# A change to a kernel

A Trainium2 kernel in raw Bass. Each change is traced through the code before it is run; then its result is given, and at the end why.

## The inputs

From the reference program:

~~~python
D_MODEL = 1024
BATCH = 1
SEQ = 512
DEPTH = 2
CHUNK = 64
D_MIX = D_MODEL
HEAD_DIM = 64
N_Q_HEADS = 8
N_KV_HEADS = 2
GQA_GROUP = N_Q_HEADS // N_KV_HEADS
D_ATTN = N_Q_HEADS * HEAD_DIM
D_KV = N_KV_HEADS * HEAD_DIM
WINDOW = 128
WINDOW_CHUNKS = WINDOW // CHUNK
ROPE_THETA = 10000.0
D_LRU = D_MIX - D_ATTN
LRU_BLOCKS = 8
LRU_BLOCK_DIM = D_LRU // LRU_BLOCKS
LRU_CONV_WIDTH = 4
LRU_C = 8.0
D_IN_PROJ = D_ATTN + 2 * D_KV + 2 * D_LRU
D_FF = 3 * D_MODEL
FFN_CONV_WIDTH = 3
N_MOD = 6
NORM_EPS = 1e-6
MASK_VALUE = -1e30
kernel_name = "hybrid_swa_sink_rglru_convffn_sandwich_adaln"
~~~

The reference program's inputs, by name, type and shape:

~~~text
x: float32 [1, 512, 1024]
c: float32 [1, 1024]
positions: int32 [1, 512]
ada_w: float32 [2, 1024, 6144]
ada_b: float32 [2, 6144]
mix_pre_g: float32 [2, 1024]
mix_post_g: float32 [2, 1024]
w_in: float32 [2, 1024, 1792]
attn_sinks: float32 [2, 8]
lru_conv_w: float32 [2, 4, 512]
lru_conv_b: float32 [2, 512]
lru_w_a: float32 [2, 8, 64, 64]
lru_b_a: float32 [2, 512]
lru_w_x: float32 [2, 8, 64, 64]
lru_b_x: float32 [2, 512]
lru_lambda: float32 [2, 512]
grp_g_attn: float32 [2, 512]
grp_g_lru: float32 [2, 512]
w_out: float32 [2, 1024, 1024]
ffn_pre_g: float32 [2, 1024]
ffn_post_g: float32 [2, 1024]
ffn_w_up: float32 [2, 1024, 6144]
ffn_conv_w: float32 [2, 3, 6144]
ffn_conv_b: float32 [2, 6144]
ffn_w_down: float32 [2, 3072, 1024]
~~~

## The kernel

This version passes the check below. Parts that the changes do not touch are left out, as marked.

~~~python
import numpy as np
import concourse.bass as bass
from concourse import mybir
from contextlib import ExitStack
P = 128
DEPTH, SEQ, D = 2, 512, 1024
CHUNK, HD, NQ, NKV = 64, 64, 8, 2
D_ATTN, D_LRU = 512, 512
DFF = 3072
EPS = 1e-6
MASK = -1e30
THETA = 10000.0
KT = D // P
AT, LT = D_ATTN // P, D_LRU // P
QT = SEQ // P
PAIRS = DFF // P
# ... lines 17 to 22 left out
NMOD = 6
CONVW = 4
FCONV = 3
HEADS = [j + half * AT for j in range(AT) for half in range(2)]
COLS = {}
# ... lines 28 to 32 left out
    COLS[_name] = _at
    _at += _n
NPAR = _at
TWO_PI = 6.283185307179586
def _parts(value, bits, n):
    out = []
    for i in range(n):
        if i == n - 1:
            out.append(float(np.float32(value)))
        else:
            q = 2.0 ** (np.floor(np.log2(value)) - bits + 1)
            part = float(np.floor(value / q) * q)
# ... lines 45 to 49 left out
COARSE = 1024.0
class Tally:
    def __init__(self, sem):
        self.sem, self.n, self.marks = sem, 0, 0
    def mark(self, instruction):
        instruction.then_inc(self.sem, 1)
        self.n = self.n + 1
        self.marks += 1
GRP = 6
UG = 4
SLOTS_W = 6
PE_SHIFT = (1, 3, 5, 7)
# ... lines 62 to 66 left out
def build(nc, A):
    fp32, fp32r, i32 = mybir.dt.float32, mybir.dt.float32r, mybir.dt.int32
    ALU, ACT, AX = mybir.AluOpType, mybir.ActivationFunctionType, mybir.AxisListType
    ctx = ExitStack()
    with ctx:
# ... lines 72 to 81 left out
        def sem(name):
            return ctx.enter_context(nc.semaphore(name))
# ... lines 84 to 87 left out
        I = sb("I", [P, 4, SEQ])
        adaw = sb("adaw", [P, 2, D])
        stage = at("stage", [P, 2 * KT, D], stage_at)
# ... lines 91 to 93 left out
        hH = sb("hH", [P, KT, SEQ], fp32r)
        hL = sb("hL", [P, KT, SEQ], fp32r)
        raw_at = top[0]
        raw = sb("raw", [P, SLOTS_W * KT * P])
        wL = at("wL", [P, SLOTS_W * KT * P], raw_at, fp32r)
        wH = sb("wH", [P, SLOTS_W * KT * P], fp32r)
        csb = sb("csb", [P, D])
        par = sb("par", [P, DEPTH, NPAR])
        mod = sb("mod", [P, DEPTH * NMOD, KT])
        fac = sb("fac", [P, DEPTH, 4, KT])
        gw = sb("gw", [P, 2 * LT, P])
        ones = sb("ones", [P, P])
        ident = sb("ident", [P, P])
# ... lines 107 to 109 left out
        scr = sb("scr", [P, 2 * SEQ])
        work = sb("work", [P, 2 * SEQ])
        cosT = sb("cosT", [P, SEQ])
        sinT = sb("sinT", [P, SEQ])
        sq = sb("sq", [P, SEQ])
        ssqv = sb("ssqv", [P, CHUNK + SEQ])
        ssq = ssqv[:, 0:SEQ]
# ... lines 117 to 119 left out
        sp1 = sb("sp1", [P, DEPTH, LT])
        sp2 = sb("sp2", [P, DEPTH, LT])
        sp3 = sb("sp3", [P, DEPTH, LT])
        assert top[0] <= nc.sbuf_usable_end, top[0]
# ... lines 124 to 131 stand in the diff
            return R[:, j % 4, :]
        vwf = vw[:, :, :].rearrange("p a b -> p (a b)")
        vT = ssqv[:, :]
        Rf = R[:, :, :].rearrange("p a b -> p (a b)")
        scores = [work[:, :], adaw[:, 0, :]]
# ... lines 137 to 143 stand in the diff
                     Rf[:, 0:D], Rf[:, D:2 * D]]
        def slot(n):
            return n % SLOTS_W
        def raw_of(n):
            return raw[:, slot(n) * KT * P:(slot(n) + 1) * KT * P]
        def low_of(n):
            return wL[:, slot(n) * KT * P:(slot(n) + 1) * KT * P]
        def high_of(n):
            return wH[:, slot(n) * KT * P:(slot(n) + 1) * KT * P]
        def landed(n):
            return w_in[slot(n)], n // SLOTS_W * 16
        def slab_of(t, kt):
            return t[:, kt * SLAB:(kt + 1) * SLAB]
# ... lines 157 to 171 left out
        eps = tiny[:, 56:57]
        sign = tiny[:, 57:58]
        freq = tiny[:, 58:59]
        sd8 = tiny[:, 48:56]
        rs8 = tiny[:, 88:96]
# ... lines 177 to 179 left out
        gain1 = tiny[:, 96:104]
# ... lines 181 to 183 left out
        ysd, xsum = tiny[:, 120:124], tiny[:, 124:128]
# ... lines 185 to 192 left out
        slab_hi, slab_lo, group_kt = sem("slab_hi"), sem("slab_lo"), sem("group_kt")
# ... lines 194 to 196 left out
        stage_in = [sem(f"stage_in{i}") for i in range(2 * KT)]
# ... lines 198 to 200 left out
        csil_ready, csil_mm, csb_ready = sem("csil_ready"), sem("csil_mm"), sem("csb_ready")
        shift_mm, shift_ready = sem("shift_mm"), sem("shift_ready")
        early_in, params_in, gw_in = sem("early_in"), sem("params_in"), sem("gw_in")
        x_in = [sem(f"x_in{i}") for i in range(4)]
# ... lines 205 to 216 stand in the diff
        t_hi, t_lo = sem("t_hi"), sem("t_lo")
        tmp_ready, hi_ready, lo_ready = sem("tmp_ready"), sem("hi_ready"), sem("lo_ready")
        scan_done = sem("scan_done")
# ... lines 220 to 222 left out
        v_copied, g_copied = sem("v_copied"), sem("g_copied")
# ... lines 224 to 236 left out
        IN_, UP_ = range(2)
# ... lines 238 to 246 left out
        def tile_of(t):
            return slice(t * P, (t + 1) * P)
        def x_tile(t, fh=None):
            return x[:, t * D:(t + 1) * D] if fh is None else x[:, t * D + fh * SEQ:t * D + (fh + 1) * SEQ]
# ... lines 251 to 287 left out
        def two_heads(two, w):
            first = two * 2 * SEQ + w * P
            return y[:, first:first + P]
        def turned(j, n, h):
            first = j // 2 * 2 * SEQ + h * SEQ + j % 2 * CHUNK
# ... lines 293 to 341 left out
            return ada_used, UNIT0 + u - 2 * KT + 1
        @block.sync
        def _(sp):
# ... lines 345 to 360 stand in the diff
            def refill(n):
                if n < 2 * GRP:
                    sp.wait_ge(*[(group_kt, 2), (group_kt, 3), (group_kt, 4), (group_kt, 6),
                                 (chunk_done, GRP), (chunk_done, GRP)][slot(n)])
                else:
                    sp.wait_ge(chunk_done, n - SLOTS_W + 1)
                load(n)
            def early_fill(i):
                sp.dma_start(early_slots[i], A["ada"][EARLY[i]]).then_inc(unit_in[i], 16)
            sp.wait_ge(ada_used, 2)
            early_fill(0)
            early_fill(1)
            sp.wait_ge(ada_used, 5)
            early_fill(4)
            early_fill(5)
            refill(GRP)
            refill(GRP + 1)
            sp.wait_ge(ada_used, 9)
            sp.wait_ge(shift_mm, 3)
            early_fill(6)
            early_fill(7)
            sp.wait_ge(ada_used, 11)
            sp.wait_ge(shift_mm, 4)
            early_fill(2)
# ... lines 385 to 393 stand in the diff
                for fh in range(FH):
                    sp.wait_ge(x_upd, tile_no(DEPTH - 1, 1, 0) + 2 * t + fh)
                    sp.dma_start(A["out"][tile_of(t), fh * SEQ:(fh + 1) * SEQ], x_tile(t, fh)).then_inc(stored, 16)
            sp.wait_ge(stored, 16 * QT * FH)
        @block.gpsimd
        def _(pool):
            made = 0
            def const(tile, value):
                nonlocal made
                nc.gpsimd.memset(tile, value).then_inc(consts, 1)
                made += 1
                pool.wait_ge(consts, made)
# ... lines 406 to 411 left out
            nc.gpsimd.affine_select(out=ident[:, :], in_=ident[:, :], compare_op=ALU.not_equal, fill=1.0,
                                    base=0, pattern=[[-1, P]], channel_multiplier=1).then_inc(consts, 1)
            GTT, GTS = nc.gpsimd.tensor_tensor, nc.gpsimd.tensor_scalar
            W = Tally(pool_self)
            def link(ins):
                W.mark(ins)
                pool.wait_ge(pool_self, W.n)
            pool.wait_ge(sp_recip, 1)
            lam = par[:, :, COLS["lam"]:COLS["lam"] + LT]
# ... lines 421 to 436 left out
            def ada_fill(u):
                nc.gpsimd.dma_start(ada_slots[unit_slot(u)], A["ada"][u]).then_inc(ada_in[unit_slot(u)], 16)
# ... lines 439 to 453 left out
        def _(act):
            S = Tally(act_self)
            def self_wait():
                act.wait_ge(act_self, S.n)
            def split_step(n):
                if n >= DEPTH * NCH:
                    return
                act.wait_ge(*landed(n))
                nc.scalar.activation(high_of(n), raw_of(n), ACT.Copy).then_inc(w_hi, 1)
# ... lines 463 to 469 stand in the diff
                act.wait_ge(fac_ready, row + 1)
                with nc.allow_non_contiguous_dma(reason="a column of factors becomes a row"):
                    act.dma_start(A["grow"][row].rearrange("(k p) -> p k", p=P),
                                  fac[:, row // 2, 1 + 2 * (row % 2), :]).then_inc(g_out, 16)
            def gate_read(row):
                act.wait_ge(g_out, 16 * [1, 2, 4, 4][row])
                act.dma_start(gate_row.rearrange("p a b -> p (a b)"),
                              A["grow"][row:row + 1, :].broadcast_to([P, D])).then_inc(g_in, 16)
            def y_square(l, k, fh, t):
# ... lines 479 to 481 left out
                else:
                    act.wait_ge(y_read, read_no(l, DOWN2, fh, t))
# ... lines 484 to 486 left out
                nc.scalar.activation(sqo[t % 2], src, ACT.Square,
                                     accum_out=ysum[fh][:, t:t + 1]).then_inc(y_sq, 1)
            def y_root(l, k, t):
                act.wait_ge(y_sum, tile_no(l, k, t))
                if k == 0:
                    nc.scalar.activation(ysd[:, t:t + 1], ysum[0][:, t:t + 1], ACT.Sqrt, scale=1.0 / D).then_inc(y_sd, 1)
                else:
                    nc.scalar.activation(ysd[:, t:t + 1], ysum[0][:, t:t + 1], ACT.Sqrt, bias=eps,
                                         scale=1.0 / D).then_inc(y_sd, 1)
            def x_root(l, k, t):
# ... lines 497 to 499 left out
                nc.scalar.activation(xsd[:, t:t + 1], xsum[:, t:t + 1], ACT.Sqrt, bias=eps,
                                     scale=1.0 / D).then_inc(x_sd, 1)
            def x_scaled(l, k, t):
                act.wait_ge(x_rs, tile_no(l, k, t))
                nc.scalar.activation(y_tile(t), x_tile(t), ACT.Copy, scale=xrs[:, t:t + 1]).then_inc(x_hat, 1)
            def tmp_lower(l, k, t):
# ... lines 506 to 508 left out
                for kt in range(KT // 2):
                    last = nc.scalar.activation(y_tile(t)[:, kt * P:(kt + 1) * P], bank(6)[:, kt * P:(kt + 1) * P],
                                                ACT.Identity, bias=shifts[:, kt:kt + 1], scale=gains[:, kt:kt + 1])
                last.then_inc(tmp_a, 1)
            def hi_part(l, k, t, part):
                act.wait_ge(tmp_d if part else tmp_a, tile_no(l, k, t))
                nc.scalar.activation(hH[:, 4 * part:4 * part + 4, tile_of(t)],
                                     y_tile(t, part).rearrange("p (k q) -> p k q", k=4), ACT.Copy).then_inc(t_hi, 1)
            act.wait_ge(consts, 2)
# ... lines 518 to 536 stand in the diff
                self_wait()
                S.mark(nc.scalar.activation(sinT[:, :], sinT[:, :], ACT.Sin, scale=sign))
                S.mark(nc.scalar.activation(cosT[:, :], cosT[:, :], ACT.Square))
                self_wait()
                nc.scalar.activation(cosT[:, :], cosT[:, :], ACT.Identity, bias=ones[:, 0:1],
                                     scale=-2.0).then_inc(rope_ready, 1)
# ... lines 543 to 554 stand in the diff
                    cols = slice(0, 2 * HALF)
                else:
                    cols = slice(0, HALF)
                act.wait_ge(*pair_done(l, IN_, h, i))
                if rope_no(l, h, i) > 2:
                    act.wait_ge(rope_done, rope_no(l, h, i) - 2)
                if i == 2:
                    if h == 0:
                        act.wait_ge(v_pad, l + 1)
                    nc.scalar.activation(vT[:, CHUNK + h * HALF:CHUNK + (h + 1) * HALF],
                                         pair_bank(IN_, h, i)[:, HALF:2 * HALF], ACT.Copy).then_inc(v_copied, 1)
# ... lines 566 to 621 left out
            for l in range(DEPTH):
                B = l * NCH
                par_l = par[:, l, :]
                def x_bias(j):
                    act.wait_ge(chunk_done, B + FIRST_X + j + 1)
                    nc.scalar.activation(xc[:, j, :], bank(in_bank(FIRST_X + j)), ACT.Identity, bias=pcol(l, "lcb", j),
                                         scale=pcol(l, "lcw", (CONVW - 1) * LT + j)).then_inc(x_base, 1)
# ... lines 629 to 645 left out
                def gate_tanhs(j):
# ... lines 647 to 651 left out
                    for b in range(2):
                        rows, other = block_rows(b), block_rows(1 - b)
                        last = nc.scalar.activation(I[rows, j, :], bank(bx)[other, :], ACT.Tanh,
                                                    bias=bias2[rows, l, LT + j:LT + j + 1], scale=0.5)
                    last.then_inc(gates_done, 1)
                def decays(j):
# ... lines 658 to 661 left out
                    nc.scalar.activation(R[:, j, :], R[:, j, :], ACT.Tanh, bias=half_log,
                                         scale=half_log).then_inc(aT_ready, 1)
# ... lines 664 to 869 left out
                for g in range(GROUPS):
                    for c in range(UG if g == 0 else 0, 2 * KT):
# ... lines 872 to 881 left out
                        nc.scalar.activation(
                            R[:, c % 4, :], bank(up_bank(u)), ACT.Identity,
                            bias=par_l[:, COLS["fcb"] + col:COLS["fcb"] + col + 1],
                            scale=pcol(l, "fcw", 2 * 2 * PAIRS + col)).then_inc(f_base, 1)
# ... lines 886 to 919 left out
        def _(dve):
            V = Tally(dve_self)
            TT, TS, STT = nc.vector.tensor_tensor, nc.vector.tensor_scalar, nc.vector.scalar_tensor_tensor
            def self_wait():
                dve.wait_ge(dve_self, V.n)
            def link(ins):
                V.mark(ins)
                self_wait()
# ... lines 928 to 933 left out
            def dot_unit(tile, seg, kt):
                nonlocal used
                STT(out=tile, in0=tile, scalar=1.0, in1=csb[:, :], op0=ALU.mult, op1=ALU.mult,
                    accum_out=mod[:, seg, kt:kt + 1]).then_inc(ada_used, 1)
                used += 1
# ... lines 939 to 953 left out
            def factors(l, which):
                seg, gain = [(1, "mix_pre"), (2, "mix_post"), (4, "ffn_pre"), (5, "ffn_post")][which]
# ... lines 956 to 959 left out
                else:
                    TT(fac[:, l, which, :], m, g, ALU.mult).then_inc(fac_ready, 1)
            def y_evict(l, stage, fh, t):
                dve.wait_ge(*y_done(l, stage, fh, t))
                acc, dst = tm_bank(stage, fh, t), y_tile(t, fh)
                if stage == DOWN0:
                    nc.vector.tensor_copy(dst, acc).then_inc(y_read, 1)
                else:
                    TT(dst, acc, dst, ALU.add).then_inc(y_read, 1)
            def y_gate(l, k, fh, t):
                dve.wait_ge(g_in, 16 * (2 * l + k + 1))
                if k == 0:
                    dve.wait_ge(y_sq, sum_no(l, k, fh, t))
                    TT(gated_y(k, t, fh), tm_bank(OUT_, fh, t), gate_row[:, fh, :], ALU.mult).then_inc(y_read, 1)
                else:
                    dve.wait_ge(y_read, read_no(l, DOWN2, fh, t))
                    V.mark(TT(gated_y(k, t, fh), y_tile(t, fh), gate_row[:, fh, :], ALU.mult))
            def y_total(l, k, t):
                dve.wait_ge(y_sq, sum_no(l, k, 1, t))
                col = slice(t, t + 1)
                if k == 0:
                    STT(out=ysum[0][:, col], in0=ysum[0][:, col], scalar=eps_a[:, col], in1=ysum[1][:, col],
                        op0=ALU.add, op1=ALU.add).then_inc(y_sum, 1)
                else:
                    TT(ysum[0][:, col], ysum[0][:, col], ysum[1][:, col], ALU.add).then_inc(y_sum, 1)
            def x_update(l, k, t):
                dve.wait_ge(y_sd, tile_no(l, k, t))
                rs = ysd[:, t:t + 1]
# ... lines 988 to 995 stand in the diff
                        op0=ALU.mult, op1=ALU.add).then_inc(x_upd, 1)
            def x_recip(l, k, t):
                dve.wait_ge(x_sd, tile_no(l, k, t))
                nc.vector.reciprocal(xrs[:, t:t + 1], xsd[:, t:t + 1]).then_inc(x_rs, 1)
            def tmp_upper(l, k, t):
                gains = fac[:, l, 2, :] if k == 0 else fac[:, l + 1, 0, :]
                shifts = mod[:, l * NMOD + 3, :] if k == 0 else mod[:, (l + 1) * NMOD, :]
                dve.wait_ge(tr_done, part_no(l, k, t, 1))
                for kt in range(KT // 2, KT):
                    last = TS(y_tile(t)[:, kt * P:(kt + 1) * P], bank(7)[:, (kt - 4) * P:(kt - 3) * P],
                              gains[:, kt:kt + 1], shifts[:, kt:kt + 1], ALU.mult, ALU.add)
                last.then_inc(tmp_d, 1)
            def lo_part(l, k, t, part):
                dve.wait_ge(t_hi, part_no(l, k, t, part))
                dst = slice(4 * part, 4 * part + 4)
                TT(hL[:, dst, tile_of(t)], y_tile(t, part).rearrange("p (k q) -> p k q", k=4),
                   hi_of(hL)[:, dst, tile_of(t)], ALU.subtract).then_inc(t_lo, 1)
            def hi_of(dst):
                return (hH if dst is hL else mH)[:, :, :].bitcast(fp32)
            dve.wait_ge(early_in, 48)
            dve.wait_ge(c_exp, 1)
            link(TS(ctmp, ctmp, 1.0, None, ALU.add))
# ... lines 1018 to 1076 stand in the diff
                cols = slice(0, wide * HALF)
                r = rope_no(l, h, i)
                t1 = [scr[:, SEQ:SEQ + wide * HALF], R[:, 3, 0:wide * HALF]][r % 2]
                t2 = swaps[r % 2][:, cols]
# ... lines 1081 to 1083 left out
                V.mark(TT(both(t1), both(pair_bank(IN_, h, i)[:, cols]), turn(cosT), ALU.mult))
                link(TT(both(t2), both(t2), turn(sinT), ALU.mult))
                if i == 0:
                    TT(kd[:, CHUNK + h * HALF:CHUNK + (h + 1) * HALF], t1[:, 0:HALF], t2[:, 0:HALF], ALU.add)
                    windows = lambda t: t[:, HALF:].rearrange("p (w q) -> p w q", w=4)
                    TT(turned(0, 1, h), windows(t1), windows(t2), ALU.add).then_inc(rope_done, 1)
                elif i == 1:
                    windows = lambda t: t.rearrange("p (j w q) -> p j w q", j=2, w=4)
                    TT(turned(1, 2, h), windows(t1), windows(t2), ALU.add).then_inc(rope_done, 1)
                else:
                    windows = lambda t: t.rearrange("p (w q) -> p w q", w=4)
                    TT(turned(3, 1, h), windows(t1), windows(t2), ALU.add).then_inc(rope_done, 1)
# ... lines 1096 to 1155 left out
            for l in range(DEPTH):
# ... lines 1157 to 1207 left out
                def drive(j):
                    dve.wait_ge(root_ready, l + 1)
                    dve.wait_ge(gated_ready, l * LT + j + 1)
                    TT(I[:, j, :], I[:, j, :], R[:, j, :], ALU.mult).then_inc(drive_ready, 1)
# ... lines 1212 to 1215 left out
                def product(j):
                    if j < LT - 1:
                        dve.wait_ge(gelu_ready, l + 1)
                    else:
                        dve.wait_ge(g_copied, (l + 1) * LT)
                    dve.wait_ge(scan_done, l * LT + j + 1)
                    TT(yt(AT + j), yt(AT + j), xc[:, j, :], ALU.mult).then_inc(l_ready, 1)
# ... lines 1223 to 1229 left out
                def attn_fold(t):
                    dve.wait_ge(o_squared, l * QT + t + 1)
                    link(TT(sqo[t][:, 0:2 * P], sqo[t][:, 0:2 * P], sqo[t][:, 2 * P:4 * P], ALU.add))
                    TT(sqo[t][:, 0:P], sqo[t][:, 0:P], sqo[t][:, P:2 * P], ALU.add).then_inc(o_folded, 1)
                def lru_fold(j):
                    dve.wait_ge(lsq_ready, l * LT + j + 1)
                    ins = TT(I[:, 0, :], I[:, 0, :], I[:, j, :], ALU.add)
                    if j == 1:
                        link(ins)
# ... lines 1239 to 1250 stand in the diff
                    dve.wait_ge(lru_hi, lru_no(l, j))
                    TT(mL[:, AT + j, :], yt(AT + j), mH[:, AT + j, :].bitcast(fp32), ALU.subtract).then_inc(lru_lo, 1)
                O0 = B + NPROJ
# ... lines 1254 to 1533 left out
        def _(pe):
            def mm(out, a, b, start, stop, **kw):
                return nc.tensor.matmul(out, a, b, start=start, stop=stop, **kw)
# ... lines 1537 to 1556 left out
            def half_products(acc, n, h, hi_, lo_, kts, opens, closes, ready=None):
                for kt in kts:
                    a, al = block_pair(n, kt)
                    first = opens and kt == kts[0]
                    final = closes and kt == KT - 1
                    if ready:
                        hi_sem, hi_value, lo_sem, lo_value = ready(kt)
                        pe.wait_ge(hi_sem, hi_value)
                        pair_mm(acc, a, hi_[:, kt, part_of(h)], first, False)
                        pair_mm(acc, al, hi_[:, kt, part_of(h)], False, False)
                        pe.wait_ge(lo_sem, lo_value)
                        last = pair_mm(acc, a, lo_[:, kt, part_of(h)], False, final)
                        continue
                    pair_mm(acc, a, hi_[:, kt, part_of(h)], first, False)
                    pair_mm(acc, a, lo_[:, kt, part_of(h)], False, False)
                    last = pair_mm(acc, al, hi_[:, kt, part_of(h)], False, final)
                return last
            def pair_acc(stage, h, c):
                return pair_bank(stage, h, c // 2)[:, (c % 2) * HALF:(c % 2 + 1) * HALF]
            def finish(last, h, c):
                if h:
# ... lines 1578 to 1592 stand in the diff
                    for c in range(GRP):
                        a, al = block_pair(c, kt)
# ... lines 1595 to 1609 stand in the diff
                for h in range(2):
                    for i in range(pairs):
                        for kt in range(KT):
                            if i == 0 and kt % 4 == 0:
                                pe.wait_ge(t_hi, part_no(l, k, 2 * h + 1, kt // 4))
                                pe.wait_ge(t_lo, part_no(l, k, 2 * h + 1, kt // 4))
                            for c in (2 * i, 2 * i + 1):
                                if h == 0 and kt == 0:
                                    pe.wait_ge(*low_done(n0 + c))
                                last = half_products(pair_acc(stage, h, c), n0 + c, h, hH, hL, [kt],
# ... lines 1620 to 1658 left out
            def late_tiles(l, stage, k):
# ... lines 1660 to 1666 left out
                pe.wait_ge(y_read, read_no(l, stage, 0, 1))
# ... lines 1668 to 1674 left out
            def last_down(l, ready):
                lower, upper = range(KT // 2), range(KT // 2, KT)
                for kt in range(KT):
                    if kt % 2 == 0:
                        weights_of(l, DOWN2, 0, kt // 2)
                    for t in (0, 1):
                        if kt == 0:
                            pe.wait_ge(y_read, read_no(l, DOWN1, 1, t))
# ... lines 1683 to 1697 left out
            def pair_passes(l, stage, fh, ready=None):
                for pair in range(2):
                    for kt in range(KT):
                        for t in (2 * pair, 2 * pair + 1):
                            if pair == 0 and kt % 2 == 0 and t == 0:
                                pe.wait_ge(*low_done(l * NCH + tm_first(stage) + KP * fh + kt // 2))
# ... lines 1704 to 1718 stand in the diff
            def shift_sums(kt):
                pe.wait_ge(stage_in[2 * kt + 1], 16)
                for k in range(KT):
                    last = mm(bank(7)[:, 8 + kt:9 + kt], stage[:, 2 * kt + 1, k * P:(k + 1) * P], csil[:, k:k + 1],
                              k == 0, k == KT - 1)
                last.then_inc(shift_mm, 1)
            pe.wait_ge(consts, NCONST)
            pe.wait_ge(nil_ready, 1)
            pe.wait_ge(csil_ready, 1)
            for kt in range(KT):
                last = mm(bank(6, 2)[:, kt * P:(kt + 1) * P], csil[:, kt:kt + 1].broadcast_to([P, P]), ident[:, :],
                          True, True)
            last.then_inc(csil_mm, 1)
            for h in range(2):
# ... lines 1733 to 1741 stand in the diff
                    ba, bx = GATE_BANKS
                    pe.wait_ge(taps_done, l * LT + j + 1)
                    if j == 0:
                        pe.wait_ge(gw_in, 16 * (l + 1))
# ... lines 1746 to 1753 left out
                def values(h):
                    pe.wait_ge(v_copied, 2 * l + h + 1)
                    pe.wait_ge(rope_done, rope_no(l, h, 2) if h == 0 else rope_no(l, h, 0))
                    for w in range(4):
                        first = (4 * h + w) * CHUNK
# ... lines 1759 to 1995 left out
def kernel(**inputs):
# ... lines 1997 to 1999 left out
    L = DEPTH
# ... lines 2001 to 2032 left out
    for kt in PE_SHIFT:
        ada[kt] = blocks[:, :, 0, kt, :].transpose(1, 0, 2).reshape(P, D)
    gw = np.zeros((L, P, 2 * LT, P), np.float32)
    for which, name in enumerate(("lru_w_a", "lru_w_x")):
# ... lines 2037 to 2041 left out
    par = np.empty((L, P, NPAR), np.float32)
# ... lines 2043 to 2050 left out
    put("lcw", columns(a["lru_conv_w"].reshape(L, CONVW * D_LRU)))
    put("fcw", columns(a["ffn_conv_w"].reshape(L, FCONV * 2 * DFF)))
    row_head = np.array([[kv * AT + 2 * two + p // CHUNK for kv in range(NKV) for _ in range(2) for two in range(AT // 2)]
                         for p in range(P)])
    put("sink", a["attn_sinks"][:, row_head])
    half = HD // 2
# ... lines 2057 to 2063 stand in the diff
        "in_inv_freq": np.tile(inv, P // half).reshape(P, 1),
    }
    nc = bacc.Bacc("TRN2", target_bir_lowering=False, num_devices=1)
    A = {}
    for name, arr in arrays.items():
        A[name[3:]] = nc.dram_tensor(name, arr.shape, mybir.dt.from_np(arr.dtype), kind="ExternalInput").ap()
    A["out"] = nc.dram_tensor("out_0", (SEQ, D), mybir.dt.float32, kind="ExternalOutput").ap()
    A["grow"] = nc.dram_tensor("grow", (2 * DEPTH, D), mybir.dt.float32, kind="Internal").ap()
    build(nc, A)
# ... lines 2073 to 2075 left out
~~~

## The check

Each version is built for the chip and then run in the instruction-level simulator with its race detector on. The run must end, and the outputs must be finite and agree with the reference within bounds. A version can fail by a data race, a semaphore race, a deadlock, NaN or inf, wrong values, a read of memory that it has not written, or a refusal by the build. The simulator fills memory that was never written with NaN and refuses most reads of bytes that still belong to an earlier tile.

## Change 1, to the kernel above

~~~diff
--- before.py
+++ after.py
@@ -124,8 +124,6 @@
         ps = ctx.enter_context(nc.psum_tensor("ps", [P, 8 * SEQ], fp32))
         def bank(b, n=1):
             return ps[:, b * SEQ:(b + n) * SEQ]
-        def xt(j):
-            return x[:, j * SEQ:(j + 1) * SEQ]
         def yt(j):
             return y[:, j * SEQ:(j + 1) * SEQ]
         def rt(j):
@@ -137,7 +135,7 @@
         probsT = [scr[:, :], adaw[:, 1, :]]
         swaps = [scr[:, 0:SEQ], sq[:, :]]
         sqb = [sq[:, :], work[:, SEQ:2 * SEQ]]
-        presq = [scr[:, :], vwf, work[:, :], gw[:, :, :].rearrange("p a b -> p (a b)")]
+        first = [scr[:, :], vwf, work[:, :], gw[:, :, :].rearrange("p a b -> p (a b)")]
         EARLY = range(2 * KT, 3 * KT)
         early_slots = [stage[:, s, :] for s in (0, 1, 12, 13, 4, 5, 10, 11)]
         ada_slots = [stage[:, 10, :], stage[:, 11, :], adaw[:, 0, :], adaw[:, 1, :], vwf,
@@ -205,12 +203,14 @@
         consts, nil_ready = sem("consts"), sem("nil_ready")
         dve_self, act_self = sem("dve_self"), sem("act_self")
         c_exp, sp_exp, sp_recip, sp_ready = sem("c_exp"), sem("sp_exp"), sem("sp_recip"), sem("sp_ready")
-        presq_ready, presq_used, pool_self = sem("presq_ready"), sem("presq_used"), sem("pool_self")
+        pool_self = sem("pool_self")
+        first_sum, first_sd, first_rs = sem("first_sum"), sem("first_sd"), sem("first_rs")
+        first_hat, first_turned = [sem(f"first_hat{t}") for t in range(4)], sem("first_turned")
         ang_ready, rope_ready = sem("ang_ready"), sem("rope_ready")
-        ssq_ready, cols_ready, sd_ready = sem("ssq_ready"), sem("cols_ready"), sem("sd_ready")
+        cols_ready, sd_ready = sem("cols_ready"), sem("sd_ready")
         rs_ready, rb_ready = sem("rs_ready"), sem("rb_ready")
         fac_ready, g_out, g_in = sem("fac_ready"), sem("g_out"), sem("g_in")
-        xt_in, tm_done, y_read = sem("xt_in"), sem("tm_done"), sem("y_read")
+        tm_done, y_read = sem("tm_done"), sem("y_read")
         y_sq, y_sum, y_sd = sem("y_sq"), sem("y_sum"), sem("y_sd")
         x_upd, x_sd, x_rs, x_hat = sem("x_upd"), sem("x_sd"), sem("x_rs"), sem("x_hat")
         tr_done, tmp_a, tmp_d = sem("tr_done"), sem("tmp_a"), sem("tmp_d")
@@ -345,16 +345,13 @@
             sp.dma_start(craw, A["c"]).then_inc(early_in, 16)
             sp.dma_start(freq, A["inv_freq"]).then_inc(early_in, 16)
             sp.dma_start(sq[:, :].bitcast(i32), A["pos"]).then_inc(early_in, 16)
-            part = KT * SEQ // 4
-            for h in range(4):
-                sp.dma_start(x[:, h * part:(h + 1) * part], A["x"][:, h * part:(h + 1) * part]).then_inc(x_in[h], 16)
+            for t in range(QT):
+                sp.dma_start(x_tile(t), A["xt"][tile_of(t), :]).then_inc(x_in[t], 16)
             sp.dma_start(par[:, :, :], A["par"].rearrange("l p c -> p l c")).then_inc(params_in, 16)
             for kt in range(KT):
                 sp.dma_start(stage[:, 2 * kt, :], A["ada"][KT + kt]).then_inc(stage_in[2 * kt], 16)
                 sp.dma_start(stage[:, 2 * kt + 1, :], A["ada"][kt]).then_inc(stage_in[2 * kt + 1], 16)
                 sp.dma_start(slab_of(raw, kt), A["w0"][kt]).then_inc(slab_in[kt], 16)
-            sp.wait_ge(presq_used, 3)
-            sp.dma_start(gw[:, :, :], A["gw"][0]).then_inc(gw_in, 16)
             def load(n):
                 sem_, value = landed(n)
                 sp.dma_start(raw_of(n), A["w"][n]).then_inc(sem_, 16)
@@ -385,9 +382,8 @@
             early_fill(3)
             for n in range(GRP + 2, 2 * GRP):
                 refill(n)
-            sp.wait_ge(tmp_ready, KT)
-            for t in range(QT):
-                sp.dma_start(x_tile(t), A["xt"][tile_of(t), :]).then_inc(xt_in, 16)
+            sp.wait_ge(first_turned, KT)
+            sp.dma_start(gw[:, :, :], A["gw"][0]).then_inc(gw_in, 16)
             for n in range(2 * GRP, DEPTH * NCH):
                 refill(n)
             for t in range(QT):
@@ -463,7 +459,7 @@
             def fetch_sqrt():
                 nc.scalar.activation(tiny[:, 60:61], eps, ACT.Sqrt)
             def sd_step(m, src, dim, groups=1):
-                act.wait_ge(cols_ready, m + 1)
+                act.wait_ge(cols_ready, m)
                 nc.scalar.activation(sd8[:, 0:groups * QT], src[:, 0:groups * QT], ACT.Sqrt, bias=eps,
                                      scale=1.0 / dim).then_inc(sd_ready, 1)
             def gate_write(row):
@@ -518,19 +514,32 @@
             nc.scalar.activation(nil[:, :], ones[:, :], ACT.Copy, scale=0.0).then_inc(nil_ready, 1)
             act.wait_ge(early_in, 48)
             nc.scalar.activation(ctmp, craw, ACT.Exp, scale=-1.0).then_inc(c_exp, 1)
-            part = KT * SEQ // 4
-            for h in range(4):
-                act.wait_ge(x_in[h], 16)
-                nc.scalar.activation(presq[h], x[:, h * part:(h + 1) * part], ACT.Square).then_inc(presq_ready, 1)
+            act.wait_ge(consts, 3)
+            fetch_sqrt()
+            def first_square(t):
+                act.wait_ge(x_in[t], 16)
+                nc.scalar.activation(first[t], x_tile(t), ACT.Square, accum_out=xsum[:, t:t + 1]).then_inc(first_sum, 1)
+            def first_root(t, total):
+                act.wait_ge(first_sum, total)
+                nc.scalar.activation(sd8[:, t:t + 1], xsum[:, t:t + 1], ACT.Sqrt, bias=eps,
+                                     scale=1.0 / D).then_inc(first_sd, 1)
+            first_square(0)
+            first_root(0, 1)
+            first_square(1)
+            first_root(1, 2)
             act.wait_ge(csil_mm, 1)
             nc.scalar.activation(csb[:, :], bank(6, 2), ACT.Copy).then_inc(csb_ready, 1)
-            act.wait_ge(params_in, 16)
-            lam = par[:, :, COLS["lam"]:COLS["lam"] + LT]
-            S.mark(nc.scalar.activation(sp1[:, :, :], lam, ACT.Abs))
-            self_wait()
-            nc.scalar.activation(sp2[:, :, :], sp1[:, :, :], ACT.Exp, scale=-1.0).then_inc(sp_exp, 1)
-            fetch_sqrt()
-            sd_step(0, bank(7), D)
+            first_square(3)
+            first_root(2, 4)
+            first_root(3, 4)
+            act.wait_ge(first_rs, 4)
+            nc.scalar.activation(first[3], x_tile(3), ACT.Copy, scale=rs8[:, 3:4]).then_inc(first_hat[3], 1)
+            def softplus_exp():
+                act.wait_ge(params_in, 16)
+                lam = par[:, :, COLS["lam"]:COLS["lam"] + LT]
+                S.mark(nc.scalar.activation(sp1[:, :, :], lam, ACT.Abs))
+                self_wait()
+                nc.scalar.activation(sp2[:, :, :], sp1[:, :, :], ACT.Exp, scale=-1.0).then_inc(sp_exp, 1)
             def rope_tables():
                 act.wait_ge(ang_ready, 1)
                 S.mark(nc.scalar.activation(cosT[:, :], sinT[:, :], ACT.Sin, scale=0.5))
@@ -543,12 +552,17 @@
             for kt in range(KT):
                 act.wait_ge(slab_in[kt], 16)
                 nc.scalar.activation(slab_of(wH, kt), slab_of(raw, kt), ACT.Copy).then_inc(slab_hi, 1)
+                act.wait_ge(first_turned, kt + 1)
+                act.wait_ge(shift_ready, kt + 1)
+                if kt >= 4:
+                    act.wait_ge(lo_ready, kt - 3)
+                shift, gain = mod[:, 0, kt:kt + 1], fac[:, 0, 0, kt:kt + 1]
+                nc.scalar.activation(hH[:, kt, :], bank(6), ACT.Identity, bias=shift, scale=gain).then_inc(hi_ready, 1)
+                nc.scalar.activation(rt(kt), bank(6), ACT.Identity, bias=shift, scale=gain).then_inc(tmp_ready, 1)
+                if kt == 2:
+                    softplus_exp()
                 if kt == 3:
                     rope_tables()
-                act.wait_ge(shift_ready, kt + 1)
-                act.wait_ge(tmp_ready, kt + 1)
-                nc.scalar.activation(hH[:, kt, :], rt(kt), ACT.Identity, bias=mod[:, 0, kt:kt + 1],
-                                     scale=1.0).then_inc(hi_ready, 1)
             split_step(GRP)
             def in_swaps(l, h, i):
                 if i < 2:
@@ -988,8 +1002,6 @@
                 V.mark(nc.vector.reciprocal(rs, rs))
                 if k == 0:
                     dve.wait_ge(y_read, read_no(l, OUT_, 1, t))
-                    if l == 0 and t == 0:
-                        dve.wait_ge(xt_in, 16 * QT)
                 self_wait()
                 for fh in range(FH) if k == 1 and l == DEPTH - 1 else [None]:
                     STT(out=x_tile(t, fh), in0=gated_y(k, t, fh), scalar=rs, in1=x_tile(t, fh),
@@ -1018,59 +1030,66 @@
             link(nc.vector.reciprocal(ctmp, ctmp))
             TT(csil, craw, ctmp, ALU.mult).then_inc(csil_ready, 1)
             ang, turns = sinT[:, :], cosT[:, :]
-            link(nc.vector.tensor_copy(turns, sq[:, :].bitcast(i32)))
-            link(TS(ang, turns, freq, None, ALU.mult))
             def reduce_angle(unit):
                 link(TS(turns, ang, 1.0 / (TWO_PI * unit), ROUND_MAGIC, ALU.mult, ALU.add))
                 link(TS(turns, turns, ROUND_MAGIC, None, ALU.subtract))
                 for piece in PI_PARTS:
                     link(STT(out=ang, in0=turns, scalar=-piece * unit, in1=ang, op0=ALU.mult, op1=ALU.add))
-            reduce_angle(COARSE)
-            for h in range(1, 4):
-                dve.wait_ge(presq_ready, h + 1)
-                TT(scr[:, :], scr[:, :], presq[h], ALU.add).then_inc(presq_used, 1)
-                dve.wait_ge(presq_used, h)
-            TT(ssq, scr[:, 0:SEQ], scr[:, SEQ:2 * SEQ], ALU.add).then_inc(ssq_ready, 1)
+            def first_scaled(t):
+                dve.wait_ge(first_sd, t + 1)
+                nc.vector.reciprocal(rs8[:, t:t + 1], sd8[:, t:t + 1]).then_inc(first_rs, 1)
+                if t < QT - 1:
+                    dve.wait_ge(first_rs, t + 1)
+                    TS(first[t], x_tile(t), rs8[:, t:t + 1], None, ALU.mult).then_inc(first_hat[t], 1)
+            first_scaled(0)
+            dve.wait_ge(x_in[2], 16)
+            dve.wait_ge(first_sum, 2)
+            STT(out=first[2], in0=x_tile(2), scalar=1.0, in1=x_tile(2), op0=ALU.mult, op1=ALU.mult,
+                accum_out=xsum[:, 2:3]).then_inc(first_sum, 1)
+            first_scaled(1)
+            dve.wait_ge(first_sum, 3)
+            first_scaled(2)
+            first_scaled(3)
             dve.wait_ge(params_in, 16)
             gain_pre = par[:, 0, COLS["mix_pre"]:COLS["mix_pre"] + KT]
             link(STT(out=gain1, in0=bias_col(1), scalar=1.0, in1=gain_pre, op0=ALU.add, op1=ALU.mult))
             dve.wait_ge(csb_ready, 1)
+            def slab_low(kt):
+                dve.wait_ge(slab_hi, kt + 1)
+                TT(slab_of(wL, kt), slab_of(raw, kt), slab_of(wH, kt).bitcast(fp32), ALU.subtract).then_inc(slab_lo, 1)
             for kt in range(KT):
-                fcol = fac[:, 0, 0, kt:kt + 1]
                 dve.wait_ge(stage_in[2 * kt], 16)
                 dot_unit(stage[:, 2 * kt, :], 1, kt)
                 dve.wait_ge(ada_used, used)
-                V.mark(TS(fcol, mod[:, 1, kt:kt + 1], gain_pre[:, kt:kt + 1], gain1[:, kt:kt + 1], ALU.mult, ALU.add))
-                if kt == 0:
-                    dve.wait_ge(sd_ready, 1)
-                    nc.vector.reciprocal(rs8[:, 0:QT], sd8[:, 0:QT]).then_inc(rs_ready, 1)
-                if kt not in PE_SHIFT:
-                    dve.wait_ge(stage_in[2 * kt + 1], 16)
-                    dot_unit(stage[:, 2 * kt + 1, :], 0, kt)
-                if kt == 0:
-                    dve.wait_ge(sp_exp, 1)
-                    link(TS(sp1[:, :, :], sp2[:, :, :], 2.0, None, ALU.add))
-                    nc.vector.reciprocal(sp1[:, :, :], sp1[:, :, :]).then_inc(sp_recip, 1)
-                    dve.wait_ge(rb_ready, 1)
-                self_wait()
-                STT(out=rt(kt), in0=xt(kt), scalar=fcol, in1=bank(6), op0=ALU.mult, op1=ALU.mult).then_inc(tmp_ready, 1)
+                V.mark(TS(fac[:, 0, 0, kt:kt + 1], mod[:, 1, kt:kt + 1], gain_pre[:, kt:kt + 1], gain1[:, kt:kt + 1],
+                          ALU.mult, ALU.add))
                 if kt in PE_SHIFT:
+                    slab_low(kt)
                     dve.wait_ge(shift_mm, PE_SHIFT.index(kt) + 1)
                     sums = bank(7)[:, 8 + kt:9 + kt]
                 else:
+                    dve.wait_ge(stage_in[2 * kt + 1], 16)
+                    dot_unit(stage[:, 2 * kt + 1, :], 0, kt)
                     dve.wait_ge(ada_used, used)
                     sums = mod[:, 0, kt:kt + 1]
+                self_wait()
                 TT(mod[:, 0, kt:kt + 1], sums, bias_col(0, kt, 1), ALU.add).then_inc(shift_ready, 1)
-                dve.wait_ge(slab_hi, kt + 1)
-                TT(slab_of(wL, kt), slab_of(raw, kt), slab_of(wH, kt).bitcast(fp32), ALU.subtract).then_inc(slab_lo, 1)
-                dve.wait_ge(shift_ready, kt + 1)
+                if kt not in PE_SHIFT:
+                    slab_low(kt)
                 dve.wait_ge(hi_ready, kt + 1)
-                STT(out=hL[:, kt, :], in0=rt(kt), scalar=mod[:, 0, kt:kt + 1], in1=hi_of(hL)[:, kt, :],
-                    op0=ALU.add, op1=ALU.subtract).then_inc(lo_ready, 1)
+                dve.wait_ge(tmp_ready, kt + 1)
+                TT(hL[:, kt, :], rt(kt), hi_of(hL)[:, kt, :], ALU.subtract).then_inc(lo_ready, 1)
+                if kt == 1:
+                    link(nc.vector.tensor_copy(turns, sq[:, :].bitcast(i32)))
+                    link(TS(ang, turns, freq, None, ALU.mult))
+                    reduce_angle(COARSE)
                 if kt == 2:
                     PI = 3.1415925
                     reduce_angle(1.0)
                     TS(ang, ang, PI, -PI, ALU.min, ALU.max).then_inc(ang_ready, 1)
+                    dve.wait_ge(sp_exp, 1)
+                    link(TS(sp1[:, :, :], sp2[:, :, :], 2.0, None, ALU.add))
+                    nc.vector.reciprocal(sp1[:, :, :], sp1[:, :, :]).then_inc(sp_recip, 1)
             lo_chunk(GRP)
             def rope(l, h, i):
                 wide = 2 if i < 2 else 1
@@ -1239,12 +1258,12 @@
                     else:
                         ins.then_inc(l_folded, 1)
                 def ratio_step():
-                    dve.wait_ge(sd_ready, l + 2)
+                    dve.wait_ge(sd_ready, l + 1)
                     link(nc.vector.reciprocal(rs8[:, 0:2 * QT], sd8[:, 0:2 * QT]))
                     TT(ratio, sd8[:, 0:QT], rs8[:, QT:2 * QT], ALU.mult).then_inc(rs_ready, 1)
                     V.mark(STT(out=eps_a, in0=sd8[:, 0:QT], scalar=EPS * D, in1=sd8[:, 0:QT], op0=ALU.mult, op1=ALU.mult))
                 def lru_scaled(j):
-                    dve.wait_ge(rb_ready, l + 2)
+                    dve.wait_ge(rb_ready, l + 1)
                     STT(out=yt(AT + j), in0=yt(AT + j), scalar=pcol(l, "g_lru", j), in1=bank(7),
                         op0=ALU.mult, op1=ALU.mult).then_inc(lru_tmp, 1)
                 def lru_low(j):
@@ -1578,15 +1597,27 @@
                     last.then_inc(chunk_done, 1)
                 elif c % 2:
                     last.then_inc(half_done, 1)
+            def first_transposes(kt):
+                if kt:
+                    pe.wait_ge(tmp_ready, kt)
+                for t in range(QT):
+                    if kt == 0:
+                        pe.wait_ge(first_hat[t], 1)
+                    last = nc.tensor.transpose(bank(6)[:, t * P:(t + 1) * P], first[t][:, kt * P:(kt + 1) * P], ident[:, :])
+                last.then_inc(first_turned, 1)
             def first_group():
                 for kt in range(KT - 2):
                     pe.wait_ge(slab_lo, kt + 1)
                     pe.wait_ge(hi_ready, kt + 1)
                     for c in range(GRP):
                         a, al = block_pair(c, kt)
+                        if c == GRP // 2:
+                            first_transposes(kt + 1)
                         for h in range(2):
                             pair_mm(pair_acc(IN_, h, c), a, hH[:, kt, part_of(h)], kt == 0 and c % 2 == 0, False)
                             pair_mm(pair_acc(IN_, h, c), al, hH[:, kt, part_of(h)], False, False)
+                    if kt == 0:
+                        shift_sums(1)
                     if kt + 2 in PE_SHIFT:
                         shift_sums(kt + 2)
                     pe.wait_ge(lo_ready, kt + 1)
@@ -1595,15 +1626,18 @@
                         for h in range(2):
                             last = pair_mm(pair_acc(IN_, h, c), a, hL[:, kt, part_of(h)], False, False)
                     last.then_inc(group_kt, 1)
+                first_transposes(KT - 1)
                 for h in range(2):
-                    for c in range(GRP):
-                        for kt in range(KT - 2, KT):
-                            if h == 0 and c == 0:
-                                pe.wait_ge(slab_lo, kt + 1)
-                                pe.wait_ge(hi_ready, kt + 1)
-                                pe.wait_ge(lo_ready, kt + 1)
-                            last = half_products(pair_acc(IN_, h, c), c, h, hH, hL, [kt], False, c % 2 == 1)
-                        finish(last, h, c)
+                    for kts in ([KT - 2], [KT - 1]) if h == 0 else ([KT - 2, KT - 1],):
+                        for c in range(GRP):
+                            for kt in kts:
+                                if h == 0 and c == 0:
+                                    pe.wait_ge(slab_lo, kt + 1)
+                                    pe.wait_ge(hi_ready, kt + 1)
+                                    pe.wait_ge(lo_ready, kt + 1)
+                                last = half_products(pair_acc(IN_, h, c), c, h, hH, hL, [kt], False, c % 2 == 1)
+                            if kts[-1] == KT - 1:
+                                finish(last, h, c)
             def next_group(n0, l, k):
                 stage = IN_ if k else UP_
                 pairs = GRP // 2 if k else UG // 2
@@ -1704,15 +1738,9 @@
                             if kt == 0 and (fh or stage > DOWN0):
                                 pe.wait_ge(y_read, read_no(l, stage, fh, t) - 4)
                             token_products(l, stage, fh, t, kt, kt == 0, ready if t == 0 else None)
-            def norm_cols():
-                pe.wait_ge(ssq_ready, 1)
-                for t in range(QT):
-                    last = mm(bank(7)[:, t:t + 1], ssq[:, t * P:(t + 1) * P], ones[:, 0:1], True, True)
-                last.then_inc(cols_ready, 1)
-            def norm_spread(m, b, rs=rs8):
-                if m:
-                    pe.wait_ge(g_copied, m * LT)
-                pe.wait_ge(rs_ready, m + 1)
+            def norm_spread(m, b, rs):
+                pe.wait_ge(g_copied, m * LT)
+                pe.wait_ge(rs_ready, m)
                 for t in range(QT):
                     last = mm(bank(b)[:, t * P:(t + 1) * P], rs[:, t:t + 1].broadcast_to([P, P]), ident[:, :], True, True)
                 last.then_inc(rb_ready, 1)
@@ -1733,9 +1761,7 @@
                 for i in range(GRP // 2):
                     mm(pair_bank(IN_, h, i), nil[:, :], nil[:, 0:1].broadcast_to([P, SEQ]), True, True)
             pe.wait_ge(csb_ready, 1)
-            norm_cols()
-            norm_spread(0, 6)
-            shift_sums(1)
+            first_transposes(0)
             for l in range(DEPTH):
                 B = l * NCH
                 def gates(j):
@@ -2057,7 +2083,6 @@
     inv = (THETA ** (-np.arange(0, HD, 2, dtype=np.float64) / HD)).astype(np.float32)
     arrays = {
         "in_w": stream, "in_w0": slabs, "in_ada": ada, "in_gw": gw, "in_par": par,
-        "in_x": np.ascontiguousarray(a["x"][0].reshape(SEQ, KT, P).transpose(2, 1, 0)).reshape(P, KT * SEQ),
         "in_xt": np.ascontiguousarray(a["x"][0]),
         "in_c": np.ascontiguousarray(columns(a["c"][0])),
         "in_pos": np.ascontiguousarray(np.broadcast_to(a["positions"][0][None, :], (P, SEQ))),
~~~

### Trace

1. Hunks in order.
- `xt` is removed. `presq` becomes `first`: `scr`, `vwf`, `work`, `gw`, each [P, 1024].
- New semaphores are `first_sum`, `first_sd`, `first_rs`, `first_hat[0..3]`, `first_turned`; the presq, ssq and `xt_in` ones go.
- SP loads `x` token-major once. The `gw` load moves behind `first_turned >= KT`.
- ACT: squares, roots and a scaled copy replace the presq squares. `softplus_exp` moves to kt 2. `hH` and `rt` are written from bank 6.
- DVE: row scaling, one square-sum (tile 2), a reordered kt loop, and the angle work spread over kt 1 and 2.
- `sd_ready`, `rb_ready`, `rs_ready` and `cols_ready` thresholds drop by one.
- PE: `first_transposes` into bank 6, a later `shift_sums(1)`, and a split tail of `first_group`.
- Host: `in_x` is dropped.

2. x load: `x_tile(t)` is 1024 columns, 4 tiles, 4096 in all, the same size as before. `x_update` loses its `xt_in` wait. Tile t now lands before `x_in[t]`, and ACT or DVE consumes it before any update, so that removal is covered. The `before` view of `x` has no printed reader left.

3. Root chain for tile 0. ACT waits `x_in[0]`, squares into `scr` with the sum in xsum[0], and `first_sum` becomes 1. `first_root(0, 1)` sets `first_sd` 1. DVE waits 1, takes the reciprocal, waits `first_rs` 1, and overwrites `scr`. Does the overwrite collide with the square's junk output? No: `first_sd` 1 follows `first_sum` 1. Tile 1 in `vwf` is the same with value 2.

4. Tile 2: DVE waits `x_in[2]` and `first_sum` 2, then the STT writes `work` and xsum[2] and increments `first_sum`. Tile 3: ACT's `first_square(3)` follows `csil_mm` and the `csb` copy, writes `gw` and xsum[3], and also increments `first_sum`. `first_root(2, 4)` needs all four increments, so its sum is complete whichever came first.

5. Increments of `first_sum`, then: the first two are ACT's squares 0 and 1. The first two waits, `first_root(0, 1)` and `first_root(1, 2)`, precede `first_square(3)` on ACT, and the STT starts only after value 2. Those are unambiguous.

6. Which increment gives value 3? DVE executes `dve.wait_ge(first_sum, 3)` after the STT and `first_scaled(1)`. Between ACT's `first_square(3)` and DVE's STT, is there an order? ACT's way there is `x_in[3]` and `csil_mm`. `csil_mm` depends on `csil_ready`, which DVE gives before `first_scaled(0)`. Nothing makes ACT wait for the STT. On the other side, the STT waits only for `x_in[2]` and value 2. If ACT is quick, value 3 is square 3 while the STT may still be in flight; if DVE is quick, value 3 is the STT. Both increments are unordered, and this wait can be met by either.

7. Does that cost data? `first_scaled(2)` next waits `first_sd` 3, from `first_root(2, 4)`, so xsum[2] and `work` are settled before the TS rewrites `work`. Numerically the ambiguity is harmless. As a semaphore question it remains: a threshold of 3 with two engines' unordered increments competing for it, and the later `first_sd` wait does not order it.

8. Tile 3: `first_rs` reaches 4 through `first_scaled(3)`, which has no scaling of its own. ACT then scales into `gw`. ACT's wait on 4 and DVE's on `first_sd` 4 form no cycle, because ACT issues both roots first.

9. Bank 6: `first_transposes(0)` follows `csb_ready`, so ACT has read banks 6 and 7. Four transposes fill 512 columns, one fp32 bank. At kt = 1, PE waits `tmp_ready` 1; ACT's `hH` read precedes the `rt` read, and PE has waited `hi_ready` 1 too. Middle kt = 4 runs in iteration 3 with `tmp_ready` 4. Last, kt = 7 waits `tmp_ready` 7; the earlier ACT read is ahead in ACT's queue, which is strict FIFO by the Trainium skill's TensorE page.

10. Bank 7: `shift_sums(1)` runs at the end of the hi part of group step 0, then 3, 5, 7 at steps 1, 3, 5. DVE reads column 9 after `shift_mm` 1. PE writes column 11 after `hi_ready` 2, which ACT gives only after `shift_ready` 2, so that read is over. Step 3 needs `hi_ready` 4 and step 5 `hi_ready` 6, which cover columns 11 and 13 likewise.

11. Cycles: ACT kt = 1 needs `first_turned` 2 (PE step 0, after `tmp_ready` 1) and `shift_ready` 2 (after `shift_mm` 1, end of the hi part of step 0). Neither needs the `hH` or `rt` that ACT writes at kt = 1. The lo part of step 0 needs `lo_ready` 1, from DVE kt = 0. ACT kt = 4 waits `lo_ready` 1 for `rt(4)`, the slot of `rt(0)`; kt = 7 waits 4. ACT's rope tables at kt 3 wait for `ang_ready`, given by DVE at kt 2. `sp_exp` comes from ACT at kt 2 before it. No loop closes.

12. DVE factor column: `V.mark(TS(...))` is followed by `self_wait()` before the TT that gives `shift_ready`, so ACT's bias and gain have landed.

13. The group tail: for h = 0, six chunks take kt 6, then six take kt 7 and `finish`; for h = 1 each takes both. Each of the twelve accumulators gets each kt once, and the last product carries the stop. Waits for kt 7 come at c == 0.

14. Reuse: SP reloads `gw` after `first_turned` 8. Rope buffers in `scr` are written after chunk completions issued behind the transposes. `vwf` is also an ada slot filled by the pool, whose first-fill wait is left out; `sp_recip` now comes at kt 2, while transposes read `vwf` to kt 7. The lines do not settle it.

15. Counts: without the norm's first step, `sd_step` waits `cols_ready` m, and the ratio waits l + 1: 1 and 2 over the two layers. `norm_spread` matches with `rs_ready` m.

16. Weighing: orders, banks and values hold on the printed lines, with the `vwf` fill unseen. The one definite blemish is the `first_sum` wait for 3, which two unordered increments can meet; it arises on the first tiles, before any output. The forecast is a semaphore race there.

Verdict before the run: it fails with a semaphore race (chance of passing: 36 in 100).

### Result

The version passed the check.

## Why change 1 passed

A near version failed with a data race:

~~~text
RaceCondition: Single-core race (core 0)
READ(sb_tiny_79) without proper synchronization with prior op WRITE(sb_tiny_79) which is Pool instruction #7, but this READ is only synchronized with Pool instructions through #6.
Prior Instruction I-527 :  PL Memset wait:S[consts]>=2 out=[dt.float32@sb_tiny_79_set+56:[[128, 128], [1, 1]]] mode=Const constant=897988541  update:S[consts]++1
Current Instruction I-739 : ACT Activation out=[dt.float32@sb_tiny_79_set+60:[[128, 128], [1, 1]]] in=[dt.float32@sb_tiny_79_set+56:[[128, 128], [1, 1]], 0, 1, 0] func=ActivationFunctionType.Sqrt 
~~~

From that version to this one:

~~~diff
--- before.py
+++ after.py
@@ -515,4 +515,5 @@
             act.wait_ge(early_in, 48)
             nc.scalar.activation(ctmp, craw, ACT.Exp, scale=-1.0).then_inc(c_exp, 1)
+            act.wait_ge(consts, 3)
             fetch_sqrt()
             def first_square(t):
~~~

The tightest place is the early read of `eps`. `fetch_sqrt()` reads `tiny[:, 56:57]`, and each `first_root` takes it as bias. Before this change the first such read came behind `csil_mm`, which PE gives only after `pe.wait_ge(consts, NCONST)`. The change moves the read ahead of that, where ACT's earlier waits are `act.wait_ge(consts, 2)` and `early_in`. Only the added `act.wait_ge(consts, 3)` covers it.

The near version lacks that line. Its message shows the Pool memset I-527, waiting `consts>=2`, writing `sb_tiny_79_set+56` and then incrementing `consts`, so to 3. I-739, ACT's Sqrt from +56 to +60, is synchronized with Pool only through #6, and the write is #7. The rule is that a read of what another engine wrote must come behind some wait, direct or through another engine, that covers that write.

The mixed `first_sum` wait also holds. DVE queues the STT first, and `first_scaled(1)` then waits for `first_rs` 2, set by a reciprocal behind it. When `dve.wait_ge(first_sum, 3)` is reached, squares 0 and 1 and the STT have likely all counted, so square 3 decides nothing. ACT's root waits for all four.

On a chip. No chip run of this version is shown, and a pass in the simulator leaves that open.

The trace in hindsight. Steps 6 and 7 went wrong. Step 6 says the STT "may still be in flight" at `dve.wait_ge(first_sum, 3)`, without following the line between, `first_scaled(1)`. Its `dve.wait_ge(first_rs, t + 1)` needs the second reciprocal, issued after the STT on the strict FIFO DVE queue. The value is therefore likely already 3 or more, whichever order square 3 takes, and the race detector reported nothing there. Step 7 looked only at the later `first_sd` wait, and step 16 turned the leftover doubt into the verdict. The check reported no such fault. Step 13 is loose on the stop: `c % 2 == 1` gives it only to the odd chunk of each pair, so the even accumulators' last product carries none.

No step visited `act.wait_ge(consts, 3)` and `fetch_sqrt()`. Steps 3 and 4 traced `first_root` through `first_sum` but left out its `bias=eps` operand, although the diff moves that read ahead of `act.wait_ge(csil_mm, 1)`.

To carry over. When a read of a constant moves ahead of a wait that indirectly covered its setup, find the increment of its write and check that some wait, direct or through another engine, still covers it. When two engines increment one semaphore, follow each wait between an increment and the questioned wait before calling them unordered.
